# A change to a kernel

A Trainium2 kernel in Tile. Each change is traced through the code before it is run; then its result is given, and at the end why.

## The inputs

From the reference program:

~~~python
D_MODEL = 1024
BATCH = 1
SEQ = 512
DEPTH = 2
HEAD_DIM = 64
A_GROUPS = ((128, 1), (512, 4), (2048, 16))
A_HEADS_PER_GROUP = 4
A_HEADS = A_HEADS_PER_GROUP * len(A_GROUPS)
A_WIDTH = A_HEADS * HEAD_DIM
B_HEADS = D_MODEL // HEAD_DIM
B_WIDTH = B_HEADS * HEAD_DIM
N_A = DEPTH // 2
N_B = DEPTH - N_A
D_FF = 2816
CONV_W = 3
ROPE_DIM = HEAD_DIM // 4
ROPE_THETA = 500000.0
BLK = 128
EPS = 1e-6
NEG = -1e30
kernel_name = "yoco_dilated_fox_convffn_trunk"
_drawn_inputs = setup_inputs
def setup_inputs(seed: int = 0) -> dict:
    key = jax.random.key(seed)
    ks = jax.random.split(key, 14)
    def nrm(k, shape, fan_in):
        return jax.random.normal(k, shape, jnp.float32) * fan_in ** -0.5
    return {
        "x": jax.random.normal(ks[0], (BATCH, SEQ, D_MODEL), jnp.float32),
        "norm_gains": 1.0 + 0.05 * jax.random.normal(ks[1], (DEPTH, 4, D_MODEL), jnp.float32),
        "w_qkv_a": nrm(ks[2], (N_A, D_MODEL, 3 * A_WIDTH), D_MODEL),
        "w_o_a": nrm(ks[3], (N_A, A_WIDTH, D_MODEL), A_WIDTH),
        "w_q_b": nrm(ks[4], (N_B, D_MODEL, B_WIDTH), D_MODEL),
        "w_o_b": nrm(ks[5], (N_B, B_WIDTH, D_MODEL), B_WIDTH),
        "kv_norm": 1.0 + 0.05 * jax.random.normal(ks[6], (D_MODEL,), jnp.float32),
        "w_kvf": nrm(ks[7], (D_MODEL, 2 * B_WIDTH + B_HEADS), D_MODEL),
        "b_f": 3.0 + 0.5 * jax.random.normal(ks[8], (B_HEADS,), jnp.float32),
        "w_up": nrm(ks[9], (DEPTH, D_MODEL, 2 * D_FF), D_MODEL),
        "conv_w": nrm(ks[10], (DEPTH, CONV_W, 2 * D_FF), CONV_W),
        "conv_b": 0.01 * jax.random.normal(ks[11], (DEPTH, 2 * D_FF), jnp.float32),
        "w_down": nrm(ks[12], (DEPTH, D_FF, D_MODEL), D_FF),
    }
def setup_inputs(seed=0):
    import zlib
    import numpy as np
    out = dict(_drawn_inputs(seed))
    spreads = {}
    factors = {'conv_b': 4.734}
    for name, (base, spread) in spreads.items():
        noise = np.random.default_rng([zlib.crc32(name.encode()), seed]).standard_normal(out[name].shape)
        drawn = base * np.exp(spread * noise) if base else spread * noise
        out[name] = __import__('jax').numpy.asarray(drawn.astype(out[name].dtype))
    for name, factor in factors.items():
        out[name] = (out[name] * factor).astype(out[name].dtype)
    return out
~~~

## The kernel

This version passes the check below. Parts that the changes do not touch are left out, as marked.

~~~python
from contextlib import ExitStack
from itertools import chain
import concourse.bass as bass
import concourse.tile as tile
from concourse import mybir
from concourse.masks import make_identity
from concourse._compat import with_exitstack
F32 = mybir.dt.float32
F32R = mybir.dt.float32r
BF16 = mybir.dt.bfloat16
AF = mybir.ActivationFunctionType
ALU = mybir.AluOpType
# ... lines 13 to 97 left out
def trunk_kernel(ctx, tc, x, norm_gains, w_qkv_a, w_o_a, w_q_b, w_o_b, kv_norm, w_kvf, b_f,
# ... lines 99 to 104 left out
    p2 = ctx.enter_context(tc.tile_pool(name="p2", bufs=8))
# ... lines 106 to 111 left out
    def t2(shape, dt=F32, name="t2"):
        return p2.tile(shape, dt, tag="t2", name=name)
# ... lines 114 to 138 left out
        for kc in chunks:
# ... lines 140 to 230 left out
    same = cst.tile([128, 4], F32, name="same")
# ... lines 232 to 323 left out
        for kc in range(KD):
# ... lines 325 to 387 left out
                self.mix.add(b, H2)
            else:
                self.mix.add(b)
        def norm(self, b):
            self.r[b] = (rstd_halves if b == self.order[3] else rstd_h)(b)
            self.xn[b] = normed(b, self.r[b], by_half(self.gain_next))
        def transpose(self, b):
            if self.xT is None:
                self.xT = new_xT(self.name)
            transpose_in(b, self.xn.pop(b), self.xT)
    class SharedBoundary(Boundary):
        order = (2, 3, 0, 1)
        def __init__(self, gain_mix, gains, name):
            super().__init__(gain_mix, None, name)
            self.gains = gains
        def half(self, i, n, hf, o):
            b = self.order[i]
            self.mix.half(b, n, hf, o)
            if (i, n) == (3, 0):
                self.transpose(self.order[1], lambda: self.norm(self.order[2]))
            elif n == 0 and i >= 1:
                self.norm(self.order[i - 1])
            if n == 1:
                self.mix.add(b)
            if (i, n) == (2, 1):
                self.transpose(self.order[0])
        def norm(self, b):
            self.r[b] = rstd_h(b)
            self.xn[b] = xn = t4([128, D], name="xn")
            dve.tensor_scalar(xn, h[:, b, :], self.r[b], None, ALU.mult)
        def transpose(self, b, later=None):
            if self.xT is None:
                self.xT = new_xT(self.name)
                self.X = [t8([128, 4, T], name=f"xf{i}") for i in range(2)]
                self.nD = tc.dram_tile([NB, 2, 128, T], F32, name="nD")
                self.n, self.S = {}, {}
            xn, s = self.xn.pop(b), slice(b * 128, b * 128 + 128)
            pts, xfs = [], []
            for i in range(2):
                pt = bank([128, 4, 128], name="xt_ps")
                for k in range(4):
                    pe.transpose(pt[:, k, :], xn[:, (4 * i + k) * 128:(4 * i + k + 1) * 128], ident)
                xf = self.X[i][:, :, s]
                dve.tensor_tensor(xf, pt, self.gains[:, 4 * i:4 * i + 4, None].to_broadcast([128, 4, 128]), ALU.mult)
                pts.append(pt)
                xfs.append(xf)
            for i, xf in enumerate(xfs):
                hi, lo = self.xT[0][i][:, :, s], self.xT[1][i][:, :, s]
                act.copy(hi, xf)
                dve.tensor_tensor(lo, xf, hi.bitcast(F32), ALU.subtract)
            if later is not None:
                later()
            for i, pt in enumerate(pts):
                n = t2([128, T], name="nt")
                act.copy(n.rearrange("p (k c) -> p k c", k=4), pt)
                pool.dma_start(self.nD[b, i], n)
        def parts(self, name):
            (x11, x12), (x21, x22) = [[self.X[i][:, :, s] for i in range(2)] for s in (HI, LO)]
            return dict(T1=(x11, x21, x11), X3=(x21, x21, x22), T2=(x22, x22, x11), T4=(x12, x12, x22))[name]
        def sum(self, name):
            o, a, b = self.parts(name)
            dve.tensor_tensor(o, a, b, ALU.subtract)
        def split_of(self, name):
            n, s = dict(T1=(0, HI), T2=(0, LO), X3=(1, LO), T4=(1, HI))[name]
            if n not in self.S:
                self.S[n] = [t8([128, 4, T], F32R, name=f"{m}{n}") for m in ("xsh", "xsl")]
            return [self.parts(name)[0]] + [t[:, :, s] for t in self.S[n]]
        def sum_high(self, name):
            o, hi, _ = self.split_of(name)
            act.copy(hi, o)
        def sum_low(self, name, added=False):
            o, hi, lo = self.split_of(name)
            if added:
                act.activation(lo, o, AF.Copy, scale=-1.0)
                pool.dma_start(lo, o, accum_op=ALU.add)
            else:
                dve.tensor_tensor(lo, o, hi.bitcast(F32), ALU.subtract)
        def load_second(self, kc):
            if kc < KD:
                self.n[kc] = n = t2([128, NB, 128], name="nt")
# ... lines 468 to 474 stand in the diff
            dve.scalar_tensor_tensor(lo, n, g, hi.bitcast(F32), ALU.mult, ALU.subtract)
    class Final:
        order = (2, 3, 0, 1)
        narrow = True
        def __init__(self, gain_mix):
            self.mix = Mix(gain_mix)
        def out(self, b, parts=H2):
            self.mix.add(b, parts, lambda s: sp.dma_start(outv[b * 128:(b + 1) * 128, s], h[:, b, s]))
        def half(self, i, n, hf, o):
            self.mix.half(self.order[i], n, hf, o)
            if n and i < 2:
                self.out(self.order[i])
        def part(self, b, n, o, c0):
            self.mix.part(b, n, o, slice(c0, c0 + o.shape[-1]), n == 2)
            if n == 0:
                self.out(self.order[2])
            if n == 2:
                self.out(b, (slice(0, 256), slice(256, 640), slice(640, D)))
    def first_products(bd, n):
        bd.norm(3)
        outs = [bank([128, T], name="first") for _ in range(n)]
        ws = []
        for i, o in enumerate(outs):
            if i == 1:
                W.ahead -= 1
            ws.append(W.get())
            feat_mm(ws[i], bd.xT, o, LO)
            if i < 2:
                bd.transpose(2 + i)
            if i == 1:
                W.ahead = 2
        for w, o in zip(ws, outs):
            feat_mm(w, bd.xT, o, HI)
        return outs
    def load_conv(l):
        rows = t2([44, 4, 128], name="cv_rows")
        for j in range(3):
            sp.dma_start(rows[:, j, :], conv_w[l, j].rearrange("(c p) -> c p", p=128))
        sp.dma_start(rows[:, 3, :], conv_b[l].rearrange("(c p) -> c p", p=128))
        return rows
    def conv_columns(rows):
        pc = bank([128, 4, 44], name="cv_ps")
        for j in range(4):
            pe.transpose(pc[:, j, :], rows[:, j, :], ident[:44, :44])
        cp = sml.tile([128, 4, 44], F32, tag="conv", name="conv", bufs=1)
        dve.tensor_copy(cp, pc)
        return cp
    def down_sums(pairs, place, queue, lag, behind, steps=False):
        live, n = [], len(pairs)
        def store(i):
            l, j = pairs[i]
            for q, t in enumerate(live[i]):
                queue.dma_start(dT[l][j, :, q * 1024:q * 1024 + 1024], t)
        for i in range(n + lag + behind):
            if i < n:
                l, j = pairs[i]
                a, b = place()
                live.append((a, b))
                r = w_down[l][j * 256:j * 256 + 256, :].rearrange("(c p) d -> c p d", p=128)
                sp.dma_start(a, r[0])
                sp.dma_start(b[:, 0:512], r[1, :, 512:1024])
                sp.dma_start(b[:, 512:1024], r[1, :, 0:512])
            single = steps and i - lag == n - 1
            if single:
                store(i - lag - behind)
            if 0 <= i - lag < n:
                a, b = live[i - lag]
                a0, a1, b0, b1 = a[:, 0:512], a[:, 512:1024], b[:, 0:512], b[:, 512:1024]
                for o, p, m in ((a0, a1, a0), (a1, b0, a1), (b0, b0, a0), (b1, b1, b0)):
                    dve.tensor_tensor(o, p, m, ALU.subtract)
                    if single and o is not b1:
                        yield
            if i >= lag + behind and not single:
                store(i - lag - behind)
            yield
    def down_each(pairs, eng):
        stores = []
        def store():
            for dst, src in stores:
                pool.dma_start(dst, src)
# ... lines 555 to 890 left out
        before = None
# ... lines 892 to 1013 left out
        before = NF - 2, banks
# ... lines 1015 to 1261 left out
        for kc in kcs:
# ... lines 1263 to 1415 left out
    bd2 = SharedBoundary(load_gain(norm_gains[0, 3], "gain03"), gcol, "xk")
    ffn(0, bd, cp[0], bd2, 4, [(1, 1)])
# ... lines 1418 to 1424 left out
    def keys(c):
        o = bank([128, T], name="k_ps")
        feat_mm(W.get(), bd2.xT, o, ALL)
        keep_keys(c, o)
    c8 = t2([16, T], name="c8")
    def gates():
        fo = bank([48, T], name="f_ps")
        for kc in range(KD):
            for part in range(2):
                pe.matmul(fo, wfp[:, kc, :], xs(bd2.xT, kc, ALL)[part], start=kc + part == 0,
# ... lines 1435 to 1508 left out
        for kc in (2 * i, 2 * i + 1):
# ... lines 1510 to 1523 left out
    def query_input(*kcs):
        for kc in kcs:
            if kc % 4 == 0:
                for part, name in zip(xTq, ("xqh", "xql")):
                    part.append(t8([128, 4, T], F32R, name=f"{name}{kc // 4}"))
            bd2.second(xTq, kc)
    first, second = bd2.order[:2], bd2.order[2:]
# ... lines 1531 to 1534 left out
    raw = [(bd2.xT[0][i], bd2.xT[1][i]) for i in range(2)]
# ... lines 1536 to 1545 left out
    right = [None, right_values(1)]
    act.copy(s1[0], v1[0])
    W.split(W.n_split + 1)
    one_block(v11[0], 0, 1)
    W.high()
    one_block(v1[1], 1, 0)
    bd2.transpose(second[0], lambda: bd2.norm(second[1]))
    W.low()
    act.copy(s1[1], v1[1])
    right[0] = right_values(0)
    one_block(v11[1], 1, 1)
    wv = None
    W.high()
    kw, kb = [W.get() for _ in range(2)], two_banks("k_ps")
    feat_mm(kw[0], bd2.xT, kb[0], HI)
    bd2.transpose(second[1])
    feat_mm(kw[1], bd2.xT, kb[1], HI)
    bd2.sum("T1")
    bd2.sum_high("T1")
    for p in range(2):
        dve.tensor_tensor(right[1][p], right[0][p], right[1][p], ALU.add)
    W.low()
    wb = Split(right[1])
    feat_mm(kw[0], bd2.xT, kb[0], LO)
    keep_keys(0, kb[0])
    for p in range(2):
        wb.low(p)
    bd2.sum_low("T1")
    feat_mm(kw[1], bd2.xT, kb[1], LO)
    keep_keys(1, kb[1])
    kw = kb = None
    W.high_added()
    for p in range(2):
        dve.tensor_tensor(right[0][p], left[0][p], right[0][p], ALU.add)
        dve.tensor_tensor(left[0][p], left[0][p], right[1][p], ALU.add)
    bd2.sum("X3")
    bd2.sum("T2")
    keys(2)
    bd2.sum_high("T2")
    wa = Split(left[0])
    wa.low(1, True)
    wa.low(0)
    bd2.sum_low("T2")
    next(gate)
    v4 = two_banks("v_ps")
    values(v4, bd2.S[0], 256, wb)
    wb = None
    for p in range(2):
        dve.tensor_tensor(left[1][p], left[1][p], left[0][p], ALU.add)
    left[0] = None
    right[1] = None
    W.high_added()
    bd2.sum("T4")
    next(gate)
    keys(3)
    next(gate)
    v2 = two_banks("v_ps")
    values(v2, bd2.S[0], 0, wa)
    wa = None
    wc = Split(left[1])
    left = None
    wc.low(1, True)
    wc.low(0)
    Vt = [t8([128, 4, 512], name="Vt0")]
    for i in range(2):
        dve.tensor_tensor(Vt[0][:, 2 + i], v11[i], s1[i], ALU.add)
    v11 = None
    bd2.S.pop(0)
    r = [t2([128, 512], name="vr") for _ in range(2)]
    for i in range(2):
        dve.tensor_tensor(r[i], v2[i], s1[i], ALU.subtract)
    W.high_added()
    keys(4)
    next(gate)
    bd2.sum_high("X3")
    wd = Split(right[0])
    wd.low(0)
    v3 = two_banks("v_ps")
    values(v3, raw[1], 0, wc)
    wc = None
    last = [t4([128, 1024], name="vraw") for _ in range(2)]
    for p in range(2):
        sp.dma_start(two_rows(last[p]), value_rows(1, 1, p))
    bd2.load_second(0)
    wd.low(1)
    right = None
    for i in range(2):
        dve.tensor_tensor(r[i], r[i], v4[i], ALU.add)
    W.high_added()
    next(gate)
    bd2.sum_low("X3")
    keys(5)
    for i in range(2):
        dve.tensor_tensor(Vt[0][:, i], v3[i], r[i], ALU.subtract)
    v3 = r = None
    bd2.sum_high("T4")
    bd2.sum_low("T4")
    we = Split(last)
    last = None
    for p in range(2):
        we.low(p)
    Vt.append(t8([128, 4, 512], name="Vt1"))
    values(v2, bd2.S[1], 0, wd, False)
    wd = None
    r = [t2([128, 512], name="vr") for _ in range(2)]
    for i in range(2):
        dve.tensor_tensor(r[i], v2[i], s1[i], ALU.subtract)
        dve.tensor_tensor(Vt[1][:, i], v4[i], r[i], ALU.add)
    v4 = v2 = s1 = None
    W.high_added()
    for i in range(4):
        rel = t2([16, T], name="rel")
        dve.tensor_scalar(rel, c8, -1.0, c8[:, i * 128:i * 128 + 1], ALU.mult, ALU.add)
        sp.dma_start(cd[i], rel)
    v5 = two_banks("v_ps")
    values(v5, bd2.S[1], 256, we)
    we = None
# ... lines 1663 to 1673 stand in the diff
    W.ahead = 2
    for i in range(4):
        q_part(0, i)
        if i == 1:
            load_bias(2)
    q_high(0)
    q_low(0)
    prob = {}
    def f_mask(j, i):
        d = bia[j, i][:, :, i * 128:(i + 1) * 128]
        pool.affine_select(d, d, pattern=[[0, 2], [-1, 128]], compare_op=ALU.is_ge, fill=NEG, base=0,
                           channel_multiplier=1)
    sc = {}
    def f_scores(j, blocks):
        wide = blocks[0] >= 2
        if not wide:
            both = [bank([128, 2, 256], name="s_ps") for _ in range(2)]
        k = kst[j // 2][:, j % 2]
        for i in blocks:
            nn = max(256, (i + 1) * 128)
            sc[j, i] = [bank([128, T], name="s_ps") for _ in range(2)] if wide else [o[:, i] for o in both]
            for qp, kp in ((0, 0), (0, 1), (1, 0)):
                for hh in range(2):
                    own = slice(64 * hh, 64 * hh + 64)
                    pe.matmul(sc[j, i][hh][:, :nn], qT[j][own, qp, i * 128:(i + 1) * 128], k[own, kp, :nn],
                              start=qp + kp == 0, stop=qp == 1)
    def f_exp(j, i):
        n = (i + 1) * 128
        s = sc.pop((j, i))
        bias = bia.pop((j, i))
        p = t4([128, 2, T], name="prob")
        nm, ls = small(2, "nm"), small(2, "ls")
        for hh in range(2):
            dve.tensor_tensor_reduce(p[:, hh, :n], s[hh][:, :n], bias[:, hh, :n], -0.125, BIG, ALU.add, ALU.min,
                                     nm[:, hh:hh + 1])
            act.activation(p[:, hh, :n], p[:, hh, :n], AF.Exp, bias=nm[:, hh:hh + 1], scale=-1.0,
                           accum_out=ls[:, hh:hh + 1])
        prob[j, i] = (p, ls)
    def f_norm(j, i):
        n = (i + 1) * 128
        p, ls = prob[j, i]
        rl = small(2, "rl")
        dve.reciprocal(rl, ls)
        for hh in range(2):
            dve.tensor_scalar(p[:, hh, :n], p[:, hh, :n], rl[:, hh:hh + 1], None, ALU.mult)
    pT = {}
    def f_transpose(j, i):
        p, _ = prob.pop((j, i))
        for hh in range(2):
            if i >= 2 or hh == 0:
                o = bank([128, 4, 128], name="pT_ps")
                t = t2([128, 4, 128], name="pT")
            k0 = (i + 1) * hh if i < 2 else 0
            for k in range(i + 1):
                pe.transpose(o[:, k0 + k, :], p[:, hh, k * 128:(k + 1) * 128], ident)
            if i >= 2 or hh == 1:
                act.copy(t[:, :k0 + i + 1], o[:, :k0 + i + 1])
            pT[j, i, hh] = t[:, k0:k0 + i + 1]
    ops = {}
    OTb = {}
    def f_pv(j, i):
        if i == 0:
            ops[j] = bank([128, T], name="o_ps")
        o = ops[j]
        for k in range(i + 1):
            for hh in range(2):
                hd = 2 * j + hh
                pe.matmul(o[64 * hh:64 * hh + 64, i * 128:(i + 1) * 128],
                          Vt[hd // 8][:, k, (hd % 8) * 64:(hd % 8) * 64 + 64], pT[j, i, hh][:, k, :],
                          start=k == 0, stop=k == i)
        del pT[j, i, 0], pT[j, i, 1]
    def f_out_high(j):
        o = ops[j]
        if j % 2 == 0:
            OTb[j // 2] = t8([128, 2, 2, T], F32R, name=f"OTb{j // 2}")
        t = OTb[j // 2]
        act.copy(t[:, 0, j % 2, :], o)
    def f_out_low(j):
        o, t = ops.pop(j), OTb[j // 2]
        dve.tensor_tensor(t[:, 1, j % 2, :], o, t[:, 0, j % 2, :].bitcast(F32), ALU.subtract)
# ... lines 1754 to 1779 left out
        live = n < N
# ... lines 1781 to 1825 left out
        if live and (j, i) in ((0, 1), (1, 1), (2, 1), (3, 1), (4, 1), (4, 3), (5, 2), (6, 1), (7, 0)):
# ... lines 1827 to 1866 left out
~~~

## The check

Each version is built for the chip and then run in the instruction-level simulator with its race detector on. The run must end, and the outputs must be finite and agree with the reference within bounds. A version can fail by a data race, a semaphore race, a deadlock, NaN or inf, wrong values, a read of memory that it has not written, or a refusal by the build. The simulator fills memory that was never written with NaN and refuses most reads of bytes that still belong to an earlier tile. Tile gives a tile its slot at its first write; tiles of one tag take their slots in the order in which the code first writes them, while other ready work may be reordered; a deadlock over slots is found when the kernel is built.

## Change 1, to the kernel above

~~~diff
--- before.py
+++ after.py
@@ -468,7 +468,7 @@
                 s = slice((kc % 4) * 128, (kc % 4) * 128 + 128)
                 sp.dma_start(n, self.nD[:, kc // 4, :, s].rearrange("b p t -> p b t"))
         def second(self, xT, kc):
-            self.load_second(kc + 1)
+            self.load_second(kc + 2)
             n, g = self.n.pop(kc).rearrange("p b t -> p (b t)"), self.gains[:, 8 + kc:9 + kc]
             hi, lo = xs(xT, kc, ALL)
             act.activation(hi, n, AF.Identity, scale=g)
@@ -1663,11 +1663,13 @@
     for i in range(2):
         dve.tensor_tensor(Vt[1][:, 2 + i], v5[i], r[i], ALU.add)
     v5 = r = None
+    bd2.load_second(1)
     query_input(0, 1)
     keys(6)
     load_bias(0)
-    query_input(2, 3, 4, 5)
+    query_input(2, 3)
     W.split(W.n_split + 1)
+    query_input(4, 5)
     load_bias(1)
     keys(7)
     query_input(6, 7)
~~~

### Trace

1. Hunks in order.
- Hunk 1, `SharedBoundary.second`: `self.load_second(kc + 1)` becomes `kc + 2`. It touches the dict `self.n`, tiles "nt" of tag "t2" (pool `p2`, `bufs=8`), the DRAM tile `nD` and the SP queue.
- Hunk 2a: `bd2.load_second(1)` is added before `query_input(0, 1)`. One more t2 tile is written by an SP DMA.
- Hunk 2b: `query_input(2, 3, 4, 5)` is split into `(2, 3)` before `W.split(W.n_split + 1)` and `(4, 5)` after it. It touches the order of t8 tiles `xqh1`, `xql1` against what `W.split` writes, and the order of t2 loads.

2. Is every `self.n[kc]` loaded before `self.n.pop(kc)`? KD is defined in lines left out; D_MODEL 1024 / 128 and `query_input(6, 7)` as the last call give 8.
- Before the loop: `bd2.load_second(0)` (after `values(v3, ...)`) and the new `load_second(1)`. The dict holds {0, 1}.
- second(0): loads 2, pops 0, leaving {1, 2}.
- second(1): loads 3, pops 1, leaving {2, 3}.
- second(4): loads 6, pops 4, leaving {5, 6}.
- second(5): loads 7, pops 5, leaving {6, 7}.
- second(6): `load_second(8)` stops at `if kc < KD:`; pops 6. second(7): `load_second(9)` does nothing; pops 7.
Each of 0..7 is loaded once and popped once; no key is missing.

3. Indices of the load. `s = slice((kc % 4) * 128, ...)` and `self.nD[:, kc // 4, :, s]`. For kc=1: half 0, columns 128..256. For kc=7: half 1, columns 384..512. `nD` is `[NB, 2, 128, T]`; SEQ 512 over blocks 0..3 gives NB=4, and `n.rearrange("p (k c) -> p k c", k=4)` against a `[128, 4, 128]` bank gives T=512. All in range. The gain `self.gains[:, 8 + kc:9 + kc]` follows the popped kc, so tile and gain still match.

4. Who writes `nD` before the earlier reads? `pool.dma_start(self.nD[b, i], n)` in `transpose`. Blocks order[0]=2 and order[1]=3 are transposed in `half` at (2,1) and (3,0). Blocks 0 and 1 follow in `bd2.transpose(second[0], ...)` and `bd2.transpose(second[1])`. All four calls are traced before the existing `load_second(0)`, and the new `load_second(1)` stands later still. The store is on the GpSimd queue, the load on SP. The Trainium skill, "DMA: Bandwidth & Descriptors", says a DMA reading what another wrote must wait on that one's completion semaphore. `nD` comes from `tc.dram_tile`, a tracked tile, so Tile records the read-after-write and emits that wait.

5. Operand legality. The added DMA is DRAM F32 to SBUF F32 on SP: no cast, no transpose, 128 partitions in dim 0, 4 runs of 128 floats (512 bytes) per partition. It is a legal plain copy. Its SP neighbours are the `cd[i]` stores and the loads in `load_bias(0)`, which write other tiles.

6. Space. A t2 slot is 4 × 128 × 4 = 2048 bytes per partition, and `bufs=8` is unchanged, so SBUF use does not grow.

7. Can the deeper prefetch deadlock on t2 slots? Within second(kc) the order of writes demands that n(kc+2) be written after n(kc+1). A deadlock needs all 8 slots held by tiles whose last reader depends on the blocked write.
- Peak of nt tiles in traced order: n(kc), n(kc+1), n(kc+2), three against two before.
- Long-lived printed t2 tiles: `c8`, last printed read in the `rel` loop before the hunk; the `vr` pair, last read in `Vt[1][:, 2 + i]`, just before the new load; the four `rel` tiles, freed by their `cd[i]` stores. `s1` is dropped earlier.
- At `load_second(1)`: n0 is held; the `vr` pair, `rel` and `c8` have all their printed readers traced earlier, none depending on n1. A slot frees.
- Across `keys(6)` and `load_bias(0)`, {2, 3} are held instead of {2}. Across `W.split`, {4, 5} are held where before only {6} was. Across `load_bias(1)` and `keys(7)`, {6, 7} instead of {6}.
- That leaves six slots for other t2 users. The bodies of `W`, `load_bias` and `keep_keys` are left out, so their t2 use is not counted. The printed `bia[j, i][:, :, i*128:(i+1)*128]` shows two heads of up to 512 floats, 4096 bytes, above the 2048 of the printed t2 tiles. The printed holders do not reach eight.

8. Hunk 2b and the t8 tag. `if kc % 4 == 0:` makes `xqh1`, `xql1` at kc=4, first written by `act.activation(hi, ...)` and `dve.scalar_tensor_tensor(lo, ...)`. These writes are now traced after `W.split`. At the split two fewer t8 tiles are live; after `query_input(4, 5)` the live set equals the old one at `load_bias(1)`. The slot peak cannot rise. The printed readers of the query input come after `query_input(6, 7)`, in `q_part`, and `second` reads only `n`, the gains and its own `hi`, nothing the split writes.

9. Weighing. Steps 2 to 4 leave values and indices unchanged, step 5 shows a legal DMA, and step 8 shows no higher t8 peak. The one possible fault is a t2 slot deadlock at build, which the printed lines do not produce. The riskiest new access is `load_second(kc + 2)` holding a third nt tile and reaching kc 8 and 9; `if kc < KD:` closes the overrun and `bufs=8` covers the count. The version is expected to pass.

Verdict before the run: it passes the check (chance of passing: 85 in 100).

### Result

The version passed the check. It also gave the right result on a Trainium2 chip.

## Why change 1 passed

A near version deadlocked:

~~~text
DeadlockException: Deadlock detected!
Tile c8_5536 (needed by I-6054, InstTensorScalarPtr from kernel.py::1458) is waiting for a slot of tag 't2' of pool 'p2' (bufs=8); all of that tag's slots are held by nt_6041, nt_6043, s1_5542, s1_5543, u_5887, vr_5961, vr_5962, z_5849.
If the tiles on a line above must be live at the same time, raise bufs= for their tag or give some of them another tag.
  line 1865, in kernel: with _tile.TileContext(nc) as tc:
~~~

From that version to this one:

~~~diff
--- before.py
+++ after.py
@@ -1627,6 +1627,5 @@
     for p in range(2):
         sp.dma_start(two_rows(last[p]), value_rows(1, 1, p))
-    for kc in range(2):
-        bd2.load_second(kc)
+    bd2.load_second(0)
     wd.low(1)
     right = None
@@ -1665,4 +1664,5 @@
         dve.tensor_tensor(Vt[1][:, 2 + i], v5[i], r[i], ALU.add)
     v5 = r = None
+    bd2.load_second(1)
     query_input(0, 1)
     keys(6)
~~~

The weak place is the slot count of tag "t2" (`bufs=8`). `load_second(kc + 2)` needs both n0 and n1 loaded before `query_input(0, 1)`, so the position of the second load decides the case.

The near version issued both loads before `wd.low(1)`. Its message names eight holders: `nt_6041`, `nt_6043`, two `s1`, two `vr`, `u_5887` and `z_5849`. `c8_5536` needed a ninth slot for I-6054. Tile gives a slot at the first write, so `c8 = t2([16, T], name="c8")` reserves nothing. The message places the write at line 1458, in the left-out lines 1435 to 1508, which begin inside `gates()`. Its number, 6054, follows `nt_6043`, which fits the first `next(gate)` after `wd.low(1)`. The printed last readers of `nt`, `s1` and `vr` are all traced after that point. The message does not print the waits that close the cycle. The build found this deadlock, so no program reached a chip.

This version keeps only `bd2.load_second(0)` there, as the passing kernel does. The same list then has seven holders, and `c8` takes the eighth slot. `bd2.load_second(1)` stands after `v5 = r = None`, where the printed readers of `s1`, both `vr` pairs, `rel` and `c8` have already been traced. `if kc < KD:` stops the loads for kc 8 and 9. The rule comes from the code and the message.

The trace in hindsight. One sentence of step 5 is inexact: the loads of n2 and n3 in `query_input(0, 1)` follow the new load on SP, ahead of `load_bias(0)`; they too write other tiles, so the step's conclusion stands. Step 7 decided it: at `load_second(1)` the other printed t2 tiles have their readers traced earlier, so a slot frees. It did not count the tighter stretch at the first write of `c8`. There the message implies seven holders plus `c8`, eight of eight, two of them (`u`, `z`) unprinted.

Some steps rested on left-out lines, among them step 2 (KD as 8), step 5 (SP loads in `load_bias(0)`), step 7 (the size of `bia`) and step 8 (the bodies of `W.split` and `q_part`). The successful build settles step 7's open doubt on the t2 use of `W`, `load_bias` and `keep_keys`, and step 8's t8 order.

To carry over. When a prefetch is deepened or moved earlier, count the live tiles of its tag against `bufs` at every first write between the load and its last reader. Include tiles named earlier but written late, and tiles made inside helpers and generators.
